# A change to a kernel

A Trainium2 kernel in Tile. Each change is traced through the code before it is run; then its result is given, and at the end why.

## The inputs

From the reference program:

~~~python
D_MODEL = 1024
BATCH = 1
SEQ = 512
DEPTH = 1
GLA_HEADS = 4
GLA_DK = 128
GLA_DV = 128
GLA_RANK = 16
GLA_TAU = 16.0
GLA_CHUNK = 64
CONV_CH = D_MODEL // 2
CONV_K = 3
SWA_Q_HEADS = 8
SWA_KV_HEADS = 2
SWA_HEAD_DIM = 64
SWA_WINDOW = 128
D_FF = 2816
FFN_CONV_K = 3
N_BRANCH = 3
EPS = 1e-6
MIX_SIZES = (
    GLA_HEADS * GLA_DK,
    GLA_HEADS * GLA_DK,
    GLA_HEADS * GLA_DV,
    GLA_HEADS * GLA_DV,
    GLA_RANK,
    CONV_CH,
    CONV_CH,
    CONV_CH,
    SWA_Q_HEADS * SWA_HEAD_DIM,
    SWA_KV_HEADS * SWA_HEAD_DIM,
    SWA_KV_HEADS * SWA_HEAD_DIM,
    N_BRANCH * D_MODEL,
)
D_IN_TOTAL = sum(MIX_SIZES)
kernel_name = 'hybrid_gla_shortconv_swa_sink_block'
_drawn_inputs = setup_inputs
def setup_inputs(seed: int = 0) -> dict:
    key = jax.random.key(seed)
    ks = jax.random.split(key, 17)
    f32 = jnp.float32
    def nrm(k, shape, scale):
        return jax.random.normal(k, shape, f32) * scale
    return {
        'x': nrm(ks[0], (BATCH, SEQ, D_MODEL), 1.0),
        'g_mix': 1.0 + nrm(ks[1], (DEPTH, D_MODEL), 0.02),
        'w_in': nrm(ks[2], (DEPTH, D_MODEL, D_IN_TOTAL), D_MODEL ** -0.5),
        'gla_w_alpha': nrm(ks[3], (DEPTH, GLA_RANK, GLA_HEADS * GLA_DK), GLA_RANK ** -0.5),
        'gla_b_alpha': nrm(ks[4], (DEPTH, GLA_HEADS * GLA_DK), 0.02),
        'gla_norm_g': 1.0 + nrm(ks[5], (DEPTH, GLA_HEADS * GLA_DV), 0.02),
        'conv_w': nrm(ks[6], (DEPTH, CONV_K, CONV_CH), CONV_K ** -0.5),
        'swa_sinks': nrm(ks[7], (DEPTH, SWA_Q_HEADS), 0.5),
        'w_gla_o': nrm(ks[8], (DEPTH, GLA_HEADS * GLA_DV, D_MODEL), (GLA_HEADS * GLA_DV) ** -0.5),
        'w_conv_o': nrm(ks[9], (DEPTH, CONV_CH, D_MODEL), CONV_CH ** -0.5),
        'w_swa_o': nrm(ks[10], (DEPTH, SWA_Q_HEADS * SWA_HEAD_DIM, D_MODEL), (SWA_Q_HEADS * SWA_HEAD_DIM) ** -0.5),
        'w_o': nrm(ks[11], (DEPTH, D_MODEL, D_MODEL), D_MODEL ** -0.5),
        'g_ffn': 1.0 + nrm(ks[12], (DEPTH, D_MODEL), 0.02),
        'w_up': nrm(ks[13], (DEPTH, D_MODEL, 2 * D_FF), D_MODEL ** -0.5),
        'ffn_conv_w': nrm(ks[14], (DEPTH, FFN_CONV_K, 2 * D_FF), FFN_CONV_K ** -0.5),
        'w_down': nrm(ks[15], (DEPTH, D_FF, D_MODEL), D_FF ** -0.5),
        'g_final': 1.0 + nrm(ks[16], (D_MODEL,), 0.02),
    }
def setup_inputs(seed=0):
    import zlib
    import numpy as np
    out = dict(_drawn_inputs(seed))
    spreads = {}
    factors = {'gla_b_alpha': 8.0,
     'gla_norm_g': 8.0,
     'swa_sinks': 34.157,
     'g_ffn': 4.452,
     'g_final': 8.157}
    for name, (base, spread) in spreads.items():
        noise = np.random.default_rng([zlib.crc32(name.encode()), seed]).standard_normal(out[name].shape)
        drawn = base * np.exp(spread * noise) if base else spread * noise
        out[name] = __import__('jax').numpy.asarray(drawn.astype(out[name].dtype))
    for name, factor in factors.items():
        out[name] = (out[name] * factor).astype(out[name].dtype)
    return out
~~~

## The kernel

This version passes the check below.

~~~python
from contextlib import ExitStack
import concourse.bass as bass
import concourse.tile as tile
from concourse import mybir
from concourse._compat import with_exitstack
F32 = mybir.dt.float32
F32R = mybir.dt.float32r
U32 = mybir.dt.uint32
AF = mybir.ActivationFunctionType
ALU = mybir.AluOpType
AX = mybir.AxisListType
P = 128
S = 512
D = 1024
NT = S // P
KT = D // P
GH = 4
SH = 8
DFF = 2816
NFF = DFF // P
EPS = 1e-6
NSLOT = 45
GAP = 5
TAU = 16.0
FGAP = 3
LAG = 5
NCONST = 6 * P
GQ, GK, GV, GR, GA = 0, 512, 1024, 1536, 2048
CX, CB, CC = 2064, 2576, 3088
SQ, SK, GT = 3600, 4112, 4368
@with_exitstack
def trunk(ctx, tc, x, g_mix, w_in, w_alpha, b_alpha, norm_g, conv_w, sinks, w_gla, w_conv, w_swa,
          w_o, g_ffn, w_up, fconv_w, w_down, g_final, consts, out):
    nc = tc.nc
    mm = nc.tensor.matmul
    pc = ctx.enter_context(tc.tile_pool(name="pc", bufs=1))
    pw = ctx.enter_context(tc.tile_pool(name="pw", bufs=2))
    ph = ctx.enter_context(tc.tile_pool(name="ph", bufs=1))
    ps = ctx.enter_context(tc.tile_pool(name="ps", bufs=8, space=bass.MemoryType.PSUM))
    small = ctx.enter_context(tc.tile_pool(name="small", bufs=4))
    def bank():
        return ps.tile([P, 512], F32, tag="b", name="bank")
    class W:
        def __init__(self):
            self.todo, self.raw, self.done, self.pieces = [], [], [], []
            self.after, self.hold = (), False
        def add(self, *loads, n=2048):
            self.todo.append((loads, n))
        def load(self):
            loads, n = self.todo[len(self.raw)]
            raw = pw.tile([P, 2048], F32, tag="raw", name="raw", bufs=3)
            for dst, src in loads:
                nc.sync.dma_start(out=dst(raw), in_=src)
            self.raw.append(raw)
        def prepare(self):
            i = len(self.done)
            n = self.todo[i][1]
            hi = pw.tile([P, 2048], F32R, tag="whi", name="whi")
            lo = pw.tile([P, 2048], F32R, tag="wlo", name="wlo")
            self.done.append((hi, lo))
            for c in range(0, n, 1024):
                self.pieces.append((i, slice(c, min(n, c + 1024))))
        def behind(self):
            stack = ExitStack()
            for ins in self.after:
                stack.enter_context(tc.issue_after(ins.ins))
            return stack
        def piece(self):
            if self.pieces and not self.hold:
                i, c = self.pieces.pop(0)
                (hi, lo), raw = self.done[i], self.raw[i]
                with self.behind():
                    nc.scalar.copy(out=hi[:, c], in_=raw[:, c])
                    nc.vector.tensor_sub(out=lo[:, c], in0=raw[:, c], in1=hi[:, c].bitcast(F32))
        def take(self, i):
            while len(self.raw) < min(i + 3, len(self.todo)):
                self.load()
            while len(self.done) < min(i + 2, len(self.todo)):
                self.prepare()
            while self.pieces and self.pieces[0][0] <= i:
                self.piece()
            return self.done[i]
    w = W()
    at = {}
    side = []
    def tick():
        w.piece()
        for task in list(side):
            if next(task, side) is side:
                side.remove(task)
    def drain():
        while side:
            tick()
    def block(name, *loads, n=2048):
        at[name] = len(w.todo)
        w.add(*loads, n=n)
    def cols(src, c0, c, k0=0, kt=KT):
        k = src[k0 * P:(k0 + kt) * P, c0:c0 + c].rearrange("(k p) c -> p k c", p=P)
        return (lambda raw: raw[:, :kt * c].rearrange("p (k c) -> p k c", c=c)), k
    for i in range(2):
        for nm, c0 in (("gq", GQ), ("gk", GK)):
            block(f"{nm}{i}", *(
                ((lambda raw, j=j: raw[:, 1024 * j:1024 * j + 1024].rearrange("p (k c) -> p k c", c=P)),
                 w_in[:, c0 + j * P:c0 + j * P + P].rearrange("(k p) c -> p k c", p=P)) for j in range(2)
            ) if nm + str(i) == "gq0" else (cols(w_in, c0 + 256 * i, 256),))
    for i in range(2):
        block(f"gv{i}", cols(w_in, GV, 512, 4 * i, 4))
    for i in range(2):
        block(f"sq{i}", cols(w_in, SQ + 256 * i, 256))
    block("skv", cols(w_in, SK, 256))
    for i in range(2):
        for nm, c0 in (("cx", CX), ("cc", CC), ("cb", CB)):
            block(f"{nm}{i}", cols(w_in, c0 + 256 * i, 256))
    for i in range(2):
        block(f"gr{i}", cols(w_in, GR, 512, 4 * i, 4))
    for j in range(4):
        for b in range(3):
            block(f"gt{j}{b}", cols(w_in, GT + b * D + 256 * j, 256))
        block(
            f"ya{j}",
            (lambda raw: raw[:, :1024].rearrange("p (k c) -> p k c", c=256),
             w_gla[:, 256 * j:256 * j + 256].rearrange("(k p) c -> p k c", p=P)),
            (lambda raw: raw[:, 1024:].rearrange("p (k c) -> p k c", c=256),
             w_conv[:, 256 * j:256 * j + 256].rearrange("(k p) c -> p k c", p=P)),
        )
        block(
            f"yb{j}",
            (lambda raw: raw[0:64, :1024].rearrange("p (k c) -> p k c", c=256),
             w_swa[0:256, 256 * j:256 * j + 256].rearrange("(k p) c -> p k c", p=64)),
            (lambda raw: raw[64:128, :1024].rearrange("p (k c) -> p k c", c=256),
             w_swa[256:512, 256 * j:256 * j + 256].rearrange("(k p) c -> p k c", p=64)),
            n=1024,
        )
    for c in range(2):
        for i in range(2):
            block(f"wo{c}{i}", cols(w_o, 512 * c, 512, 4 * i, 4))
    for i in range(NFF // 2):
        block(f"ug{i}", cols(w_up, 256 * i, 256))
        block(f"uu{i}", cols(w_up, DFF + 256 * i, 256))
    DOWN = [(0, 2)] + [(2 + 4 * i, 4) for i in range(5)]
    for c in range(2):
        for i, (k0, kt) in enumerate(DOWN):
            block(f"wd{c}{i}", cols(w_down, 512 * c, 512, k0, kt), n=512 * kt)
    def by_channel(acc, hi, lo, xh, xl, kt=KT, n=slice(0, S)):
        todo = []
        for k in range(kt):
            todo += [(hi(k), xh(k)), (hi(k), xl(k))]
        todo += [(lo(k), xh(k)) for k in range(kt)]
        for i, (a, b) in enumerate(todo):
            mm(acc[:, n], a, b[:, n], start=i == 0, stop=i == len(todo) - 1)
            if i % 12 == 11:
                tick()
    def by_token(acc, xh, xl, hi, lo, kt, start, stop):
        for k in range(kt):
            mm(acc, xh(k), hi(k), start=start and k == 0, stop=False)
            mm(acc, xl(k), hi(k), start=False, stop=False)
        for k in range(kt):
            mm(acc, xh(k), lo(k), start=False, stop=stop and k == kt - 1)
        tick()
    def split(hi, lo, src):
        nc.scalar.copy(out=hi, in_=src)
        nc.vector.tensor_sub(out=lo, in0=src, in1=hi.bitcast(F32))
    def rstd_of(ss, n, tag, log=False):
        shape = list(ss.shape)
        v = small.tile(shape, F32, tag=tag + "v", name="v")
        r = small.tile(shape, F32, tag=tag + "r", name="r")
        t = small.tile(shape, F32, tag=tag + "t", name="t")
        nc.vector.tensor_scalar(out=v, in0=ss, scalar1=1.0 / n, scalar2=EPS, op0=ALU.mult, op1=ALU.add)
        if log:
            nc.scalar.activation(out=t, in_=v, func=AF.Ln)
            nc.scalar.activation(out=r, in_=t, func=AF.Exp, scale=-0.5)
        else:
            nc.scalar.activation(out=t, in_=v, func=AF.Sqrt)
            nc.vector.reciprocal(out=r, in_=t)
        u = small.tile(shape, F32, tag=tag + "u", name="u")
        nc.vector.tensor_mul(out=u, in0=r, in1=r)
        nc.vector.tensor_mul(out=u, in0=u, in1=v)
        nc.vector.tensor_scalar(out=u, in0=u, scalar1=-0.5, scalar2=1.5, op0=ALU.mult, op1=ALU.add)
        nc.vector.tensor_mul(out=r, in0=r, in1=u)
        return r
    def rstd_1(ss, e, n, tag, log=False):
        v = small.tile([P, 1], F32, tag=tag + "v", name="v")
        r = small.tile([P, 1], F32, tag=tag + "r", name="r")
        t = small.tile([P, 1], F32, tag=tag + "t", name="t")
        if log:
            nc.scalar.activation(out=t, in_=ss, func=AF.Ln, scale=1.0 / n, bias=e[0])
            rstd_1.last = nc.scalar.activation(out=r, in_=t, func=AF.Exp, scale=-0.5)
        else:
            nc.scalar.activation(out=t, in_=ss, func=AF.Sqrt, scale=1.0 / n, bias=e[0])
            nc.vector.reciprocal(out=r, in_=t)
        nc.vector.tensor_scalar(out=v, in0=ss, scalar1=-0.5 / n, scalar2=e[1], op0=ALU.mult, op1=ALU.add)
        nc.vector.tensor_scalar(out=v, in0=v, scalar1=r, scalar2=r, op0=ALU.mult, op1=ALU.mult)
        nc.vector.tensor_scalar(out=r, in0=v, scalar1=1.5, scalar2=r, op0=ALU.add, op1=ALU.mult)
        return r
    def rstd_part(ss, n, tag):
        e = small.tile([P, 2], F32, tag=tag + "e", name="e")
        nc.vector.tensor_scalar(out=e[:, 0:1], in0=ss, scalar1=1.0 / n, scalar2=EPS, op0=ALU.mult, op1=ALU.add)
        nc.vector.tensor_scalar_mul(e[:, 1:2], e[:, 0:1], -0.5)
        return e[:, 0:1], e[:, 1:2]
    zero = pc.tile([P, 256], F32, name="zero")
    nc.vector.memset(zero, 0.0)
    idle = bank()
    def warm(n):
        for _ in range(n):
            mm(idle[:, 0:256], zero[:, 0:P], zero, start=True, stop=True)
    warm(6)
    cm_S = ExitStack()
    pS = cm_S.enter_context(tc.tile_pool(name="pS", bufs=NSLOT, side="right"))
    cm_U = ExitStack()
    pU = cm_U.enter_context(tc.tile_pool(name="pU", bufs=1))
    def slot(dt=F32, name="s"):
        return pS.tile([P, 512], dt, tag="s", name=name)
    epsc = pc.tile([P, 2], F32, name="epsc")
    nc.vector.memset(epsc[:, 0:1], EPS)
    nc.vector.memset(epsc[:, 1:2], -0.5 * EPS)
    nc.scalar.preload_act_table_set("natural_log_exp_and_others")
    cst = pc.tile([P, NCONST], F32, name="cst")
    ident, mask, dist, after, after_t, upto_t = (cst[:, i * P:(i + 1) * P] for i in range(6))
    hs = [ph.tile([P, D], F32, name=f"h{t}") for t in range(NT)]
    rows = pc.tile([64, 3, P], F32, name="rows")
    grow = pc.tile([12, P], F32, name="grow")
    def load_x(t):
        nc.sync.dma_start(out=hs[t], in_=x[t * P:(t + 1) * P, :])
    load_x(0)
    load_x(1)
    nc.sync.dma_start(out=cst[:, 0:P], in_=consts[:, 0:P])
    nc.sync.dma_start(out=grow[0:8], in_=g_mix.rearrange("(j p) -> j p", p=P))
    nc.sync.dma_start(out=grow[8:12], in_=b_alpha.rearrange("(j p) -> j p", p=P))
    first, w.todo[0] = w.todo[0], (w.todo[0][0][:1], 2048)
    w.load()
    w.prepare()
    for t in (2, 3):
        load_x(t)
    for dst, src in first[0][1:]:
        nc.sync.dma_start(out=dst(w.raw[0]), in_=src)
    w.load()
    gaw_raw = slot(name="gaw_raw")[:, 0:128].rearrange("p (k c) -> p k c", c=16)
    nc.sync.dma_start(out=gaw_raw, in_=w_in[:, GA:GA + 16].rearrange("(k p) c -> p k c", p=P))
    wa_raw = slot(name="wa_raw")[0:96]
    for i in range(6):
        nc.sync.dma_start(out=wa_raw[16 * i:16 * i + 16], in_=w_alpha)
    nc.sync.dma_start(out=cst[:, P:NCONST], in_=consts[:, P:NCONST])
    w.load()
    nc.sync.dma_start(out=rows[0:44], in_=fconv_w.rearrange("t (j p) -> j t p", p=P))
    nc.sync.dma_start(out=rows[44:48], in_=conv_w.rearrange("t (j p) -> j t p", p=P))
    ng = slot(name="ng")
    nc.sync.dma_start(out=ng, in_=norm_g[None, :].to_broadcast([P, 512]))
    sk = pc.tile([P, SH], F32, name="sk")
    nc.sync.dma_start(out=sk, in_=sinks[None, :].to_broadcast([P, SH]))
    uh = pU.tile([P, KT, S], F32R, name="uh")
    ul = pU.tile([P, KT, S], F32R, name="ul")
    def x_norm(t):
        a = [slot(name="xn") for _ in range(2)]
        sq = pS.tile([P, D], mybir.dt.bfloat16, tag="s", name="sq")
        ss = small.tile([P, 1], F32, tag="xss", name="ss")
        nc.scalar.activation(out=sq, in_=hs[t], func=AF.Square, accum_out=ss)
        r = rstd_1(ss, (epsc[:, 0:1], epsc[:, 1:2]), D, "x", log=True)
        for i in range(2):
            x_norm.last = nc.vector.tensor_scalar_mul(a[i], hs[t][:, 512 * i:512 * i + 512], r)
        return a
    def x_transpose(t, a, tps):
        for k in range(KT):
            c = 256 * (k // 4) + P * (t % 2)
            nc.tensor.transpose(tps[k % 4][:, c:c + P], a[k // 4][:, k % 4 * P:k % 4 * P + P], ident)
    def x_split(two, tps):
        c = slice(256 * two, 256 * two + 256)
        for k in range(KT):
            tp = tps[k % 4][:, k // 4 * 256:k // 4 * 256 + 256]
            hi = nc.scalar.activation(out=uh[:, k, c], in_=tp, func=AF.Copy, scale=gmix[:, k:k + 1])
            lo = nc.vector.scalar_tensor_tensor(out=ul[:, k, c], in0=tp, scalar=gmix[:, k:k + 1],
                                                in1=uh[:, k, c].bitcast(F32), op0=ALU.mult, op1=ALU.subtract)
        return hi, lo
    def uhk(k):
        return uh[:, k, :]
    def ulk(k):
        return ul[:, k, :]
    def a_tile(name, j, n=slice(0, S), acc=None):
        if name == "gq0":
            hi, lo = (a.rearrange("p (j k c) -> p j k c", j=2, c=P)[:, j] for a in w.take(at[name]))
        else:
            hi, lo = (a.rearrange("p (k j c) -> p j k c", j=2, c=P)[:, j] for a in w.take(at[name]))
        acc = acc or bank()
        by_channel(acc, lambda k: hi[:, k], lambda k: lo[:, k], uhk, ulk, n=n)
        return acc
    def b_tiles(name):
        accs = [bank() for _ in range(NT)]
        for i in range(2):
            hi, lo = (a.rearrange("p (k c) -> p k c", c=512) for a in w.take(at[f"{name}{i}"]))
            for t in range(NT):
                tok = slice(t * P, (t + 1) * P)
                by_token(accs[t], lambda k: uh[:, 4 * i + k, tok], lambda k: ul[:, 4 * i + k, tok],
                         lambda k: hi[:, k, :], lambda k: lo[:, k, :], 4, i == 0, i == 1)
                if i:
                    yield t, accs[t]
    qs, ks = [None] * GH, [None] * GH
    def got_q(h, acc):
        qs[h] = slot(name="q")
        nc.scalar.activation(out=qs[h], in_=acc, func=AF.Copy, scale=float(P) ** -0.5)
    def got_k(h, acc):
        ks[h] = slot(name="k")
        nc.vector.tensor_copy(out=ks[h], in_=acc)
    gaws = [slot(F32R, name="gaw").rearrange("p (k c) -> p k c", c=P) for _ in range(2)]
    for gaw in gaws:
        nc.gpsimd.memset(gaw.bitcast(F32), 0.0)
    halves = [slice(0, 256), slice(256, 512)]
    pieces, w.pieces = w.pieces, []
    a0, a1 = x_norm(0), x_norm(1)
    tps = [bank() for _ in range(4)]
    x_transpose(0, a0, tps)
    cwp = bank()
    nc.tensor.transpose(cwp[:, 0:12], grow, ident[0:12, 0:12])
    gmix = pc.tile([P, 12], F32, name="gmix")
    nc.vector.tensor_copy(out=gmix, in_=cwp[:, 0:12])
    ba = gmix[:, 8:12]
    x_transpose(1, a1, tps)
    w.after = x_norm.last, rstd_1.last
    w.pieces = pieces[:1]
    w.piece()
    a2 = x_norm(2)
    w.after = x_split(0, tps)
    a3 = x_norm(3)
    acc0, acc1 = bank(), bank()
    tps = [bank() for _ in range(4)]
    w.hold = True
    a_tile("gq0", 0, halves[0], acc0)
    w.hold = False
    x_transpose(2, a2, tps)
    w.pieces = pieces[1:] + w.pieces
    w.piece()
    x_transpose(3, a3, tps)
    w.after = x_split(1, tps)
    a_tile("gq0", 1, halves[0], acc1)
    a_tile("gq0", 0, halves[1], acc0)
    got_q(0, acc0)
    a_tile("gq0", 1, halves[1], acc1)
    got_q(1, acc1)
    la = [None] * GH
    def log_a():
        wa = slot(F32R, name="wa")[0:96]
        with w.behind():
            for j, gaw in enumerate(gaws):
                raw = gaw_raw[:, 4 * j:4 * j + 4]
                for i in range(3):
                    nc.scalar.copy(out=gaw[:, :, 32 * i:32 * i + 16], in_=raw)
                for i in range(3):
                    nc.vector.tensor_sub(out=gaw[:, :, 32 * i + 16:32 * i + 32], in0=raw,
                                         in1=gaw[:, :, 32 * i:32 * i + 16].bitcast(F32))
            nc.scalar.copy(out=wa, in_=wa_raw)
            nc.vector.tensor_sub(out=wa[64:96], in0=wa_raw[64:96], in1=wa[64:96].bitcast(F32))
        w.after = ()
        yield
        gap = bank()
        for k in range(KT):
            mm(gap, gaws[k // 4][:, k % 4, :], uh[:, k, :], start=k == 0, stop=False)
            mm(gap, gaws[k // 4][:, k % 4, :], ul[:, k, :], start=False, stop=k == KT - 1)
        gl = slot(F32R, name="gl")[0:96]
        nc.scalar.copy(out=gl, in_=gap[0:96])
        nc.vector.tensor_sub(out=gl[32:64], in0=gap[32:64], in1=gl[32:64].bitcast(F32))
        yield
        yield
        for h in range(GH):
            g = bank()
            mm(g, wa[:, h * P:(h + 1) * P], gl, start=True, stop=True)
            e, z = slot(name="e"), slot(name="z")
            nc.scalar.activation(out=e, in_=g, func=AF.Abs, bias=ba[:, h:h + 1])
            nc.vector.tensor_scalar(out=z, in0=g, scalar1=ba[:, h:h + 1], scalar2=0.0, op0=ALU.add, op1=ALU.min)
            nc.scalar.activation(out=e, in_=e, func=AF.Exp, scale=-1.0)
            nc.scalar.activation(out=e, in_=e, func=AF.Ln, bias=1.0)
            yield
            nc.vector.tensor_sub(out=z, in0=z, in1=e)
            la[h] = z
    def running_sums(y, n):
        s = 1
        while s < n:
            g = y.rearrange("p (g s) -> p g s", s=2 * s)
            nc.vector.tensor_add(out=g[:, :, 2 * s - 1], in0=g[:, :, 2 * s - 1], in1=g[:, :, s - 1])
            s *= 2
        s = n // 4
        while s:
            g = y.rearrange("p (n g s) -> p n g s", s=2 * s, g=n // (2 * s))
            nc.vector.tensor_add(out=g[:, :, 1:, s - 1], in0=g[:, :, 1:, s - 1], in1=g[:, :, :-1, 2 * s - 1])
            s //= 2
    ATs, qIs, kTs, decs = [None] * GH, [None] * GH, [None] * GH, [None] * GH
    def factors(h):
        hc = slice(h * P, (h + 1) * P)
        ATs[h] = slot(name="AT")
        nc.gpsimd.memset(ATs[h], 0.0)
        B = la[h]
        running_sums(B, P)
        yield
        B8 = B.rearrange("p (c i) -> p c i", i=64)
        B4 = B.rearrange("p (n i) -> p n i", i=128)
        d1, d2, d3 = slot(name="d1"), slot(name="d2"), slot(name="d3")
        v8 = d1.rearrange("p (c i) -> p c i", i=64)
        d24 = d2.rearrange("p (n i) -> p n i", i=128)
        d34 = d3.rearrange("p (n i) -> p n i", i=128)
        nc.gpsimd.tensor_sub(out=d24, in0=B4, in1=B4[:, :, 127:128].to_broadcast([P, 4, 128]))
        nc.vector.tensor_sub(out=v8, in0=B8, in1=B8[:, :, 31:32].to_broadcast([P, 8, 64]))
        nc.vector.tensor_sub(out=d34, in0=B4, in1=B4[:, :, 63:64].to_broadcast([P, 4, 128]))
        yield
        E2 = slot(name="E2")
        nc.scalar.activation(out=E2, in_=d1, func=AF.Exp, scale=-1 / TAU)
        nc.scalar.activation(out=d1, in_=d1, func=AF.Exp, scale=1 / TAU)
        nc.scalar.activation(out=d34[:, :, 64:128], in_=d34[:, :, 64:128], func=AF.Exp, scale=1 / TAU)
        nc.scalar.activation(out=d34[:, :, 0:64], in_=d34[:, :, 0:64], func=AF.Exp, scale=-1 / TAU)
        yield
        nc.scalar.activation(out=d2, in_=d2, func=AF.Exp, scale=-1 / TAU)
        nc.scalar.activation(out=B, in_=B, func=AF.Exp, scale=1 / TAU)
        while qs[h] is None or ks[h] is None:
            yield
        q4 = qs[h].rearrange("p (n i) -> p n i", i=128)
        k4 = ks[h].rearrange("p (n i) -> p n i", i=128)
        nc.vector.tensor_mul(out=d1, in0=d1, in1=qs[h])
        nc.vector.tensor_mul(out=E2, in0=E2, in1=ks[h])
        nc.vector.tensor_mul(out=d34[:, :, 64:128], in0=d34[:, :, 64:128], in1=q4[:, :, 64:128])
        nc.vector.tensor_mul(out=d34[:, :, 0:64], in0=d34[:, :, 0:64], in1=k4[:, :, 0:64])
        yield
        decs[h] = small.tile([P, 4], F32, tag="dec", name="dec")
        nc.vector.tensor_copy(out=decs[h], in_=B4[:, :, 127])
        nc.gpsimd.tensor_mul(out=d2, in0=d2, in1=ks[h])
        nc.gpsimd.tensor_mul(out=B, in0=B, in1=qs[h])
        qIs[h] = B
        for _ in range(LAG):
            yield
        aps, xps = bank(), bank()
        for n in range(NT):
            c = slice(n * P, (n + 1) * P)
            mm(aps[:, c], E2[:, c], d1[:, c], start=True, stop=True)
        for n in range(NT):
            c = slice(n * P, (n + 1) * P)
            mm(xps[64 * (n % 2):64 * (n % 2) + 64, n // 2 * P:n // 2 * P + P], d3[:, n * P:n * P + 64], d3[:, c],
               start=True, stop=True)
        yield
        AT4 = ATs[h].rearrange("p (n i) -> p n i", i=128)
        nc.vector.copy_predicated(AT4, mask.bitcast(U32)[:, None, :].to_broadcast([P, 4, P]),
                                  aps.rearrange("p (n i) -> p n i", i=128))
        for i in range(2):
            nc.scalar.copy(out=ATs[h][0:64].rearrange("p (m n i) -> p n m i", m=2, n=2)[:, i, :, 64:128],
                           in_=xps[64 * i:64 * i + 64, 0:256].rearrange("p (m i) -> p m i", m=2)[:, :, 64:128])
        kps = bank()
        for n in range(NT - 1):
            c = slice(n * P, (n + 1) * P)
            nc.tensor.transpose(kps[:, c], d2[:, c], ident)
        yield
        kTs[h] = slot(name="kT")
        nc.scalar.copy(out=kTs[h][:, 0:384], in_=kps[:, 0:384])
    def all_factors():
        for h in range(GH):
            while la[h] is None:
                yield
            side.append(factors(h))
            for _ in range(FGAP):
                yield
    side += [log_a(), all_factors()]
    tick()
    for j in range(2):
        got_k(j, a_tile("gk0", j))
    for j in range(2):
        got_q(2 + j, a_tile("gq1", j))
    for j in range(2):
        got_k(2 + j, a_tile("gk1", j))
    cwp = bank()
    for t in range(3):
        nc.tensor.transpose(cwp[:, 64 * t:64 * t + 48], rows[0:48, t, :], ident[0:48, 0:48])
    cw = pc.tile([P, 3, 48], F32, name="cw")
    nc.vector.tensor_copy(out=cw, in_=cwp[:, 0:192].rearrange("p (t j) -> p t j", t=3)[:, :, 0:48])
    vs = []
    for t, acc in b_tiles("gv"):
        v = slot(name="v")
        nc.scalar.copy(out=v, in_=acc)
        vs.append(v)
    Os = [None] * NT
    def normed(n, O):
        sq = slot(name="osq")
        nc.scalar.activation(out=sq, in_=O, func=AF.Square)
        yield
        ss = small.tile([P, GH], F32, tag="oss", name="oss")
        nc.vector.reduce_sum(ss, sq.rearrange("p (h v) -> p h v", h=GH), axis=AX.X)
        r = rstd_of(ss, P, "o", log=True)
        yield
        O4 = O.rearrange("p (h v) -> p h v", h=GH)
        nc.vector.tensor_mul(out=O4, in0=O4, in1=r[:, :, None].to_broadcast([P, GH, P]))
        nc.gpsimd.tensor_mul(out=O, in0=O, in1=ng)
        Os[n] = O
    def states():
        while None in kTs:
            yield
        St = None
        for n in range(NT):
            c = slice(n * P, (n + 1) * P)
            ops = bank()
            for h in range(GH):
                hc = slice(h * P, (h + 1) * P)
                mm(ops[:, hc], ATs[h][:, c], vs[n][:, hc], start=True, stop=n == 0)
                if n:
                    mm(ops[:, hc], qIs[h][:, c], St[:, hc], start=False, stop=True)
            if n < NT - 1:
                sps = bank()
                for h in range(GH):
                    hc = slice(h * P, (h + 1) * P)
                    mm(sps[:, hc], kTs[h][:, c], vs[n][:, hc], start=True, stop=True)
            yield
            if n < NT - 1:
                Sn = slot(name="St")
                if n == 0:
                    nc.vector.tensor_copy(out=Sn, in_=sps)
                else:
                    for h in range(GH):
                        hc = slice(h * P, (h + 1) * P)
                        nc.vector.scalar_tensor_tensor(out=Sn[:, hc], in0=St[:, hc], scalar=decs[h][:, n:n + 1],
                                                       in1=sps[:, hc], op0=ALU.mult, op1=ALU.add)
                St = Sn
            O = slot(name="O")
            nc.scalar.copy(out=O, in_=ops)
            side.append(normed(n, O))
            yield
    side.append(states())
    lower, upper = slice(0, 64), slice(64, 128)
    sqs = []
    for t in range(4):
        acc = a_tile(f"sq{t // 2}", t % 2)
        for a, b in ((lower, upper), (upper, lower)):
            q = slot(F32R, name="sq")
            nc.scalar.activation(out=q[a], in_=acc[a], func=AF.Copy, scale=0.125)
            nc.vector.scalar_tensor_tensor(out=q[b], in0=acc[a], scalar=0.125, in1=q[a].bitcast(F32),
                                           op0=ALU.mult, op1=ALU.subtract)
            sqs.append(q)
    acc = a_tile("skv", 0)
    skh, skl = ([slot(F32R, name=name) for _ in range(2)] for name in ("skh", "skl"))
    for g, a in enumerate((lower, upper)):
        for b in (lower, upper):
            nc.scalar.copy(out=skh[g][b], in_=acc[a])
        for b in (lower, upper):
            nc.vector.tensor_sub(out=skl[g][b], in0=acc[a], in1=skh[g][a].bitcast(F32))
    acc = a_tile("skv", 1)
    svT = slot(name="svT")
    nc.vector.tensor_copy(out=svT, in_=acc)
    bias = [slot(name="bias") for _ in range(2)]
    for h in range(SH):
        nc.gpsimd.tensor_scalar_mul(bias[h // 4][:, h % 4 * P:h % 4 * P + P], dist, 2.0 ** -(h + 1))
    osh = [slot(F32R, name="osh") for _ in range(4)]
    osl = [slot(F32R, name="osl") for _ in range(4)]
    sv = slot(name="sv")
    def values():
        vps = bank()
        for t in range(NT):
            c = slice(t * P, (t + 1) * P)
            nc.tensor.transpose(vps[:, c], svT[:, c], ident)
        yield
        nc.vector.tensor_copy(out=sv, in_=vps)
    none = pc.tile([P, P], F32, name="none")
    nc.gpsimd.memset(none, -1e30)
    def window(n):
        c = slice(n * P, (n + 1) * P)
        kc = slice(n * P - P, n * P + P) if n else slice(0, 256)
        cur = slice(P, 2 * P) if n else slice(0, P)
        mx = small.tile([P, SH], F32, tag="mx", name="mx")
        sb = [None] * SH
        def scores(pr):
            sps = [bank() for _ in range(2)]
            for i in range(2):
                for g in range(2):
                    rg = upper if i else lower
                    q = sqs[4 * g + 2 * pr + i]
                    s_ = sps[i][:, 256 * g:256 * g + 256]
                    mm(s_, q[:, c], skh[g][:, kc], start=True, stop=False)
                    mm(s_, q[rg, c], skl[g][rg, kc], start=False, stop=True)
            return sps
        def biased(pr, sps):
            for i in range(2):
                s = slot(name="sc")[:, 0:256].rearrange("p (g j) -> p g j", g=2)
                ps2 = sps[i].rearrange("p (g j) -> p g j", g=2)
                nc.scalar.copy(out=s, in_=ps2[:, :, cur])
                nc.vector.copy_predicated(s, after.bitcast(U32)[:, None, :].to_broadcast([P, 2, P]),
                                          ps2[:, :, 0:P] if n else none[:, None, :].to_broadcast([P, 2, P]))
                for g in range(2):
                    h = 4 * g + 2 * pr + i
                    nc.vector.tensor_tensor_reduce(out=s[:, g, :], in0=s[:, g, :],
                                                   in1=bias[g][:, h % 4 * P:h % 4 * P + P], scale=1.0, scalar=-3e38,
                                                   op0=ALU.add, op1=ALU.max, accum_out=mx[:, h:h + 1])
                    sb[h] = s[:, g, :]
        s0 = scores(0)
        yield
        s1 = scores(1)
        biased(0, s0)
        yield
        biased(1, s1)
        nm = small.tile([P, SH], F32, tag="nm", name="nm")
        nc.vector.tensor_max(out=mx, in0=mx, in1=sk)
        nc.vector.tensor_scalar_mul(nm, mx, -1.0)
        es = small.tile([P, SH], F32, tag="es", name="es")
        nc.vector.tensor_add(out=es, in0=sk, in1=nm)
        yield
        nc.scalar.activation(out=es, in_=es, func=AF.Exp)
        rs = small.tile([P, SH], F32, tag="rs", name="rs")
        for h in range(SH):
            nc.scalar.activation(out=sb[h], in_=sb[h], func=AF.Exp, bias=nm[:, h:h + 1], accum_out=rs[:, h:h + 1])
        yield
        yield
        nc.vector.tensor_add(out=rs, in0=rs, in1=es)
        nc.vector.reciprocal(out=rs, in_=rs)
        for h in range(SH):
            nc.vector.tensor_scalar_mul(sb[h], sb[h], rs[:, h:h + 1])
        yield
        kts = range(0 if n else 1, 2)
        pts, pps = {}, []
        for g in range(2):
            pps.append(bank())
            for i in range(4):
                nc.tensor.transpose(pps[g][:, i * P:(i + 1) * P], sb[4 * g + i], ident)
        yield
        for kt in kts:
            for g in range(2):
                pts[kt, g] = slot(name="pt")
                nc.vector.tensor_mul(out=pts[kt, g].rearrange("p (i q) -> p i q", i=4),
                                     in0=pps[g].rearrange("p (i q) -> p i q", i=4),
                                     in1=(upto_t if kt else after_t)[:, None, :].to_broadcast([P, 4, P]))
        yield
        ops = bank()
        for kt in kts:
            for g in range(2):
                t = n - 1 + kt
                mm(ops[64 * g:64 * g + 64, :], sv[:, t * P + 64 * g:t * P + 64 * g + 64], pts[kt, g],
                   start=kt == kts[0], stop=kt == 1)
        yield
        for i in range(4):
            split(osh[i][:, c], osl[i][:, c], ops[:, i * P:(i + 1) * P])
    def windows():
        for n in range(NT):
            side.append(window(n))
            for _ in range(GAP):
                yield
    side.append(values())
    side.append(windows())
    def conv3(acc, cwj, name):
        y = slot2(name=name)
        nc.scalar.activation(out=y, in_=acc, func=AF.Copy, scale=cw[:, 2, cwj:cwj + 1])
        nc.vector.scalar_tensor_tensor(out=y[:, 1:], in0=acc[:, :S - 1], scalar=cw[:, 1, cwj:cwj + 1],
                                       in1=y[:, 1:], op0=ALU.mult, op1=ALU.add)
        nc.vector.scalar_tensor_tensor(out=y[:, 2:], in0=acc[:, :S - 2], scalar=cw[:, 0, cwj:cwj + 1],
                                       in1=y[:, 2:], op0=ALU.mult, op1=ALU.add)
        return y
    slot2 = slot
    och, ocl = [], []
    for i in range(2):
        xs_ = []
        for j in range(2):
            acc = a_tile(f"cx{i}", j)
            a = slot(name="cx")
            nc.scalar.copy(out=a, in_=acc)
            xs_.append(a)
        ys = []
        for j in range(2):
            acc = a_tile(f"cc{i}", j)
            nc.vector.tensor_mul(out=xs_[j], in0=acc, in1=xs_[j])
            ys.append(conv3(xs_[j], 44 + 2 * i + j, "cy"))
        for j in range(2):
            acc = a_tile(f"cb{i}", j)
            nc.vector.tensor_mul(out=ys[j], in0=acc, in1=ys[j])
            hi, lo = slot(F32R, name="och"), slot(F32R, name="ocl")
            split(hi, lo, ys[j])
            och.append(hi)
            ocl.append(lo)
    ogh = [slot(F32R, name="ogh") for _ in range(4)]
    ogl = [slot(F32R, name="ogl") for _ in range(4)]
    def gated(t, acc):
        c = slice(t * P, (t + 1) * P)
        s = slot(name="sg")
        nc.scalar.activation(out=s, in_=acc, func=AF.Sigmoid)
        nc.vector.tensor_mul(out=s, in0=acc, in1=s)
        nc.vector.tensor_mul(out=s, in0=s, in1=Os[t])
        yield
        yield
        tp = bank()
        for h in range(GH):
            nc.tensor.transpose(tp[:, h * P:(h + 1) * P], s[:, h * P:(h + 1) * P], ident)
        yield
        for h in range(GH):
            split(ogh[h][:, c], ogl[h][:, c], tp[:, h * P:(h + 1) * P])
    for t, acc in b_tiles("gr"):
        side.append(gated(t, acc))
    mh, ml = [], []
    for j in range(4):
        gts = []
        for b in range(3):
            for i in range(2):
                acc = a_tile(f"gt{j}{b}", i)
                g = slot(name="g")
                nc.scalar.activation(out=g, in_=acc, func=AF.Sigmoid)
                gts.append(g)
        assert not side
        ya = [a.rearrange("p (b k c) -> p b k c", b=2, c=256) for a in w.take(at[f"ya{j}"])]
        for b, (xh, xl) in enumerate(((ogh, ogl), (och, ocl), (osh, osl))):
            if b == 2:
                yb = [a[:, :1024].rearrange("p (k c) -> p k c", c=256) for a in w.take(at[f"yb{j}"])]
            hi, lo = (ya[0][:, b], ya[1][:, b]) if b < 2 else yb
            for i in range(2):
                c = slice(i * P, (i + 1) * P)
                acc = bank()
                by_channel(acc, lambda k: hi[:, k, c], lambda k: lo[:, k, c], lambda k: xh[k], lambda k: xl[k], 4)
                g = gts[2 * b + i]
                nc.vector.tensor_mul(out=g, in0=acc, in1=g)
                m = gts[i]
                if b == 1:
                    nc.gpsimd.tensor_add(out=m, in0=m, in1=g)
                if b == 2:
                    nc.vector.tensor_add(out=m, in0=m, in1=g)
                    hi_, lo_ = slot(F32R, name="mh"), slot(F32R, name="ml")
                    split(hi_, lo_, m)
                    mh.append(hi_)
                    ml.append(lo_)
    cm_U.close()
    pU = cm_U.enter_context(tc.tile_pool(name="pU2", bufs=1))
    uh = pU.tile([P, KT, S], F32R, name="uh2")
    ul = pU.tile([P, KT, S], F32R, name="ul2")
    gf = [slot(name="gf") for _ in range(2)]
    for i in range(2):
        nc.gpsimd.dma_start(out=gf[i], in_=g_ffn[None, 512 * i:512 * i + 512].to_broadcast([P, 512]))
    he = []
    hss = [small.tile([P, 2], F32, tag="hss", name="hss") for _ in range(NT)]
    def add_to_h(t, c, acc, ss, sq):
        cc = slice(512 * c, 512 * c + 512)
        nc.vector.tensor_add(out=hs[t][:, cc], in0=acc, in1=hs[t][:, cc])
        nc.scalar.activation(out=sq, in_=hs[t][:, cc], func=AF.Square, accum_out=ss[:, c:c + 1])
    def h_norm(t):
        r = rstd_1(hss[t][:, 1:2], he[t], D, "h")
        a = [slot(name="hn") for _ in range(2)]
        for i in range(2):
            nc.vector.scalar_tensor_tensor(out=a[i], in0=hs[t][:, 512 * i:512 * i + 512], scalar=r,
                                           in1=gf[i], op0=ALU.mult, op1=ALU.mult)
        return a
    def h_split(t, a):
        for i in range(2):
            tp = bank()
            for k in range(4):
                nc.tensor.transpose(tp[:, k * P:(k + 1) * P], a[i][:, k * P:(k + 1) * P], ident)
            tp4 = tp.rearrange("p (k t) -> p k t", k=4)
            c = slice(t * P, (t + 1) * P)
            split(uh[:, 4 * i:4 * i + 4, c], ul[:, 4 * i:4 * i + 4, c], tp4)
    def wo_part(accs, c, i, t):
        hi, lo = (a.rearrange("p (k c) -> p k c", c=512) for a in w.take(at[f"wo{c}{i}"]))
        tok = slice(t * P, (t + 1) * P)
        by_token(accs[t], lambda k: mh[4 * i + k][:, tok], lambda k: ml[4 * i + k][:, tok],
                 lambda k: hi[:, k, :], lambda k: lo[:, k, :], 4, i == 0, i == 1)
    accs = [bank() for _ in range(NT)]
    for i in range(2):
        for t in range(NT):
            wo_part(accs, 0, i, t)
            if i:
                add_to_h(t, 0, accs[t], hss[t], slot(name="hsq"))
                he.append(rstd_part(hss[t][:, 0:1], D, "h"))
    accs = [bank() for _ in range(NT)]
    hn = []
    for two in range(2):
        for i in range(2):
            for t in (2 * two, 2 * two + 1):
                wo_part(accs, 1, i, t)
                if i:
                    add_to_h(t, 1, accs[t], hss[t], slot(name="hsq"))
                    hn.append(h_norm(t))
                elif two:
                    h_split(t - 2, hn[t - 2])
    first3 = [("ug0", 0), ("ug0", 1), ("uu0", 0)]
    early = []
    for i, (name, j) in enumerate(first3):
        early.append(a_tile(name, j, halves[0]))
        if i:
            h_split(1 + i, hn[1 + i])
    cm_S.close()
    cm_F = ExitStack()
    pF = cm_F.enter_context(tc.tile_pool(name="pF", bufs=1, side="right"))
    def slot2(name="s"):
        return pF.tile([P, 512], F32, tag="t", name=name, bufs=22)
    gf = pF.tile([P, D], F32, name="gf")
    nc.gpsimd.dma_start(out=gf, in_=g_final[None, :].to_broadcast([P, D]))
    def up_tile(name, j):
        if early and (name, j) in first3:
            return a_tile(name, j, halves[1], early.pop(0))
        return a_tile(name, j)
    prods = []
    xs = [None] * len(DOWN)
    def split_prods(i):
        k0, kt = DOWN[i]
        xs[i] = [[], []]
        for k in range(kt):
            for part, name in zip(xs[i], ("xh", "xl")):
                part.append(pF.tile([P, 512], F32R, tag="t", name=name, bufs=22))
            split(xs[i][0][k], xs[i][1][k], prods[k0 + k])
            yield
    for i in range(NFF // 2):
        gs = []
        if i == NFF // 2 - 1:
            side.append(split_prods(0))
        for j in range(2):
            y = conv3(up_tile(f"ug{i}", j), 2 * i + j, "yg")
            nc.scalar.activation(out=y, in_=y, func=AF.Silu)
            gs.append(y)
        for j in range(2):
            y = conv3(up_tile(f"uu{i}", j), NFF + 2 * i + j, "yu")
            p = pF.tile([P, 512], F32, name=f"p{2 * i + j}")
            nc.vector.tensor_mul(out=p, in0=y, in1=gs[j])
            prods.append(p)
    ss2 = [small.tile([P, 2], F32, tag="fss", name="fss") for _ in range(NT)]
    def down_part(accs, c, i, t):
        kt = DOWN[i][1]
        hi, lo = (a[:, :512 * kt].rearrange("p (k c) -> p k c", c=512) for a in w.take(at[f"wd{c}{i}"]))
        tok = slice(t * P, (t + 1) * P)
        by_token(accs[t], lambda k: xs[i][0][k][:, tok], lambda k: xs[i][1][k][:, tok],
                 lambda k: hi[:, k, :], lambda k: lo[:, k, :], kt, i == 0, i == len(DOWN) - 1)
    last = len(DOWN) - 1
    fe = []
    for c in range(2):
        accs = [bank() for _ in range(NT)]
        for i in range(last + 1 if c == 0 else last - 1):
            drain()
            side.append(split_prods((i + 1) % len(DOWN)))
            for t in range(NT):
                down_part(accs, c, i, t)
                if i == last:
                    add_to_h(t, 0, accs[t], ss2[t], slot2(name="fsq"))
                    fe.append(rstd_part(ss2[t][:, 0:1], D, "f"))
                    nc.gpsimd.tensor_mul(out=hs[t][:, 0:512], in0=hs[t][:, 0:512], in1=gf[:, 0:512])
    drain()
    side.append(split_prods(last))
    for two in range(2):
        for i in (last - 1, last):
            for t in (2 * two, 2 * two + 1):
                down_part(accs, 1, i, t)
                if i == last:
                    add_to_h(t, 1, accs[t], ss2[t], slot2(name="fsq"))
                    r = rstd_1(ss2[t][:, 1:2], fe[t], D, "f")
                    nc.scalar.activation(out=hs[t][:, 0:512], in_=hs[t][:, 0:512], func=AF.Copy, scale=r)
                    nc.vector.scalar_tensor_tensor(out=hs[t][:, 512:], in0=hs[t][:, 512:], scalar=r,
                                                   in1=gf[:, 512:], op0=ALU.mult, op1=ALU.mult)
                    nc.sync.dma_start(out=out[t * P:(t + 1) * P, :], in_=hs[t])
            drain()
    cm_F.close()
    cm_U.close()
_INS = ["x", "g_mix", "w_in", "gla_w_alpha", "gla_b_alpha", "gla_norm_g", "conv_w", "swa_sinks", "w_gla_o",
        "w_conv_o", "w_swa_o", "w_o", "g_ffn", "w_up", "ffn_conv_w", "w_down", "g_final"]
def _constants():
    import numpy as np
    i = np.arange(P)
    ident = np.eye(P, dtype=np.float32)
    same = (i[:, None] // 64) == (i[None, :] // 64)
    mask = ((i[:, None] <= i[None, :]) & same).astype(np.float32)
    dist = -((i[:, None] - i[None, :]) % P).astype(np.float32)
    after = (i[None, :] > i[:, None]).astype(np.float32)
    return np.concatenate([ident, mask, dist, after, after.T, 1 - after.T], axis=1).astype(np.float32)
def kernel(**inputs):
    import numpy as np
    import concourse.bacc as bacc
    from concourse.bass_utils import run_bass_kernel_spmd
    nc = bacc.Bacc("TRN2", target_bir_lowering=False, num_devices=1)
    arrays, args = {}, []
    for name in _INS + ["consts"]:
        if name == "consts":
            a = _constants()
        else:
            a = np.ascontiguousarray(inputs[name])
            if name != "g_final":
                a = a[0]
        arrays[f"in_{name}"] = a
        args.append(nc.dram_tensor(f"in_{name}", a.shape, mybir.dt.from_np(a.dtype), kind="ExternalInput").ap())
    out = nc.dram_tensor("out", (S, D), F32, kind="ExternalOutput").ap()
    with tile.TileContext(nc, schedule_with_timeline_sim=True) as tc:
        trunk(tc, *args, out)
    r = run_bass_kernel_spmd(nc, [arrays], core_ids=[0])
    return r.results[0]["out"].reshape(1, S, D)
~~~

## The check

Each version is built for the chip and then run in the instruction-level simulator with its race detector on. The run must end, and the outputs must be finite and agree with the reference within bounds. A version can fail by a data race, a semaphore race, a deadlock, NaN or inf, wrong values, a read of memory that it has not written, or a refusal by the build. The simulator fills memory that was never written with NaN and refuses most reads of bytes that still belong to an earlier tile. Tile gives a tile its slot at its first write; tiles of one tag take their slots in the order in which the code first writes them, while other ready work may be reordered; a deadlock over slots is found when the kernel is built.

## Change 1, to the kernel above

~~~diff
--- before.py
+++ after.py
@@ -19,7 +19,7 @@
 DFF = 2816
 NFF = DFF // P
 EPS = 1e-6
-NSLOT = 45
+NSLOT = 44
 GAP = 5
 TAU = 16.0
 FGAP = 3
@@ -221,6 +221,7 @@
     grow = pc.tile([12, P], F32, name="grow")
     def load_x(t):
         nc.sync.dma_start(out=hs[t], in_=x[t * P:(t + 1) * P, :])
+    squares = pc.tile([P, D], F32, name="squares")
     load_x(0)
     load_x(1)
     nc.sync.dma_start(out=cst[:, 0:P], in_=consts[:, 0:P])
@@ -251,9 +252,8 @@
     ul = pU.tile([P, KT, S], F32R, name="ul")
     def x_norm(t):
         a = [slot(name="xn") for _ in range(2)]
-        sq = pS.tile([P, D], mybir.dt.bfloat16, tag="s", name="sq")
         ss = small.tile([P, 1], F32, tag="xss", name="ss")
-        nc.scalar.activation(out=sq, in_=hs[t], func=AF.Square, accum_out=ss)
+        nc.scalar.activation(out=squares, in_=hs[t], func=AF.Square, accum_out=ss)
         r = rstd_1(ss, (epsc[:, 0:1], epsc[:, 1:2]), D, "x", log=True)
         for i in range(2):
             x_norm.last = nc.vector.tensor_scalar_mul(a[i], hs[t][:, 512 * i:512 * i + 512], r)
@@ -770,7 +770,7 @@
     cm_F = ExitStack()
     pF = cm_F.enter_context(tc.tile_pool(name="pF", bufs=1, side="right"))
     def slot2(name="s"):
-        return pF.tile([P, 512], F32, tag="t", name=name, bufs=22)
+        return pF.tile([P, 512], F32, tag="t", name=name, bufs=20)
     gf = pF.tile([P, D], F32, name="gf")
     nc.gpsimd.dma_start(out=gf, in_=g_final[None, :].to_broadcast([P, D]))
     def up_tile(name, j):
@@ -784,7 +784,7 @@
         xs[i] = [[], []]
         for k in range(kt):
             for part, name in zip(xs[i], ("xh", "xl")):
-                part.append(pF.tile([P, 512], F32R, tag="t", name=name, bufs=22))
+                part.append(pF.tile([P, 512], F32R, tag="t", name=name, bufs=20))
             split(xs[i][0][k], xs[i][1][k], prods[k0 + k])
             yield
     for i in range(NFF // 2):
~~~

### Trace

1. The diff, in order.
 - `NSLOT` goes from 45 to 44: pool `pS`, tag `s`, 2048 B a slot.
 - `squares` is added to `pc`: [128, 1024] F32, 4096 B per partition, one buffer.
 - In `x_norm` the bf16 tile `sq` (one `s` slot per call) goes, and the Square activation writes `squares`.
 - Both users of tag `t` in `pF` go from `bufs=22` to `bufs=20`.

2. Does it fit? Unchanged pools, in bytes per partition:
 - `pw`: raw 3×8192, whi 2×8192, wlo 2×8192, which is 57344.
 - `ph`: 4×4096 = 16384. `pU`: 32768.
 - `pc` without `squares`: 1024 + 3072 + 1536 + 512 + 576 + 512 plus about 128 of small tiles, near 7360.
 - `small`: 24 tags × 4 × 32 = 3072.
 - Sum: 116928.

 Before, the FFN phase had `pF` = 22×2048 + 4096 + 22×2048 = 94208 against `pS` = 92160, so the peak was 211136. Now `pS` + `squares` = 90112 + 4096 = 94208, and `pF` + `squares` = 40960 + 4096 + 45056 + 4096 = 94208. The peak is the same 211136. The Trainium skill's SBUF page gives about 208 KiB usable, 212992. It fits.

3. Is `squares` legal and ordered? ScalarE reads `hs[t]` in SBUF and writes F32 in SBUF, with `accum_out=ss` as before. Nothing reads `squares`; only `ss` is used. Four calls write the same bytes on ScalarE, and Tile tracks the write-after-write on that tile. The Trainium skill's ScalarE pages give FP32 internal compute and the accumulator as a sum of fp32 results, so the output dtype does not alter `ss`. No value changes.

4. Do 20 `t` slots suffice? The up loop holds `gs` (2) and one `yu`, plus 4 tiles from `split_prods(0)` in the last trip: about 7. Down with i=0: xs[0] 4 + xs[1] 8 = 12. Middle, i=2: 8 + 8 = 16. At i=5, c=0: 8 + 4 + one `fsq` = 13. In the tail xs[4] 8 + xs[5] 8 + `fsq` = 17. The `drain()` inside `for i` finishes xs[5] before its matmuls. 17 ≤ 20.

5. Do 44 `s` slots suffice? Number the ticks: two per `a_tile`, one per `by_token`, the explicit `tick()` being T1. `factors(0..3)` start at T6, T9, T12, T15 and end by T26. At T15: four AT, four B, 12 of d1/d2/d3/E2, q and k of two heads, `ng`: about 25. At the front, raw tiles, `gaw`, `wa` and eight `xn` are fewer, and the four `sq` are gone.

6. `states` runs from T26, `normed` to T36. At T31: AT 4, B 4, v 1, ng 1, `sqs` 8, keys 4, St 2, O 3, osq 1: 28.

7. Windows start at T35, T40, T45, T50, ten steps each. At T47 and T48 the live set is: `sqs` 8, skh/skl 4, bias 2, sv 1, O 4, osh/osl 8, which makes 27. Window 1 has `pt` 4, window 2 has `sc` 4, the first convolution half has och/ocl 4, and one `cx` is live after T47. The total is 40. At T50: 27 + 4 + 4 + 2 = 37. After T51 `sqs` and the keys are finished, which frees 12.

8. Could the mixing phase be tighter? ogh/ogl, och/ocl and osh/osl are 24, `gts` 6, mh/ml at most 8: 38. During `gr` and the first gates, O and `sg` add at most 8 to that 24, with few gates. The `wo` phase holds mh/ml 8, gf 2, hn 8 and a square. All are below 44.

9. Could first-write order still make a cycle? Each first write finds enough earlier tiles whose last accesses precede it in code order, since the count peaks near 40 of 44 and 17 of 20. A stall on a slot then waits only on earlier work. A slip of one or two in the T48 count would still leave room.

10. Could removing `sq` disturb `issue_after`? `rstd_1.last` and `x_norm.last` remain the Exp and the scaling; the weight pieces are ordered behind the same instructions, and `x_norm(2)` comes later in code. No back edge appears.

11. Weighing: no fault found. The riskiest item is tag `s` around T48, closed by the count of 40 against `NSLOT = 44`; the reuse of `squares` is closed by its having no reader and by tracked writes. A pass is forecast.

Verdict before the run: it passes the check (chance of passing: 90 in 100).

### Result

The version passed the check.

## Why change 1 passed

A near version deadlocked:

~~~text
DeadlockException: Deadlock detected!
Tile squares_96 (needed by I-138, InstActivation from kernel.py::256) is waiting for a slot of tag 'raw' of pool 'pw' (bufs=3); all of that tag's slots are held by raw_102, raw_109, raw_121.
If the tiles on a line above must be live at the same time, raise bufs= for their tag or give some of them another tag.
  line 866, in kernel: with tile.TileContext(nc, schedule_with_timeline_sim=True) as tc:
~~~

From that version to this one:

~~~diff
--- before.py
+++ after.py
@@ -20,5 +20,5 @@
 NFF = DFF // P
 EPS = 1e-6
-NSLOT = 45
+NSLOT = 44
 GAP = 5
 TAU = 16.0
@@ -222,5 +222,5 @@
     def load_x(t):
         nc.sync.dma_start(out=hs[t], in_=x[t * P:(t + 1) * P, :])
-    squares = pw.tile([P, 2 * D], F32, tag="raw", name="squares", bufs=3)
+    squares = pc.tile([P, D], F32, name="squares")
     load_x(0)
     load_x(1)
@@ -254,5 +254,5 @@
         a = [slot(name="xn") for _ in range(2)]
         ss = small.tile([P, 1], F32, tag="xss", name="ss")
-        nc.scalar.activation(out=squares[:, t % 2 * D:t % 2 * D + D], in_=hs[t], func=AF.Square, accum_out=ss)
+        nc.scalar.activation(out=squares, in_=hs[t], func=AF.Square, accum_out=ss)
         r = rstd_1(ss, (epsc[:, 0:1], epsc[:, 1:2]), D, "x", log=True)
         for i in range(2):
@@ -771,5 +771,5 @@
     pF = cm_F.enter_context(tc.tile_pool(name="pF", bufs=1, side="right"))
     def slot2(name="s"):
-        return pF.tile([P, 512], F32, tag="t", name=name, bufs=22)
+        return pF.tile([P, 512], F32, tag="t", name=name, bufs=20)
     gf = pF.tile([P, D], F32, name="gf")
     nc.gpsimd.dma_start(out=gf, in_=g_final[None, :].to_broadcast([P, D]))
@@ -785,5 +785,5 @@
         for k in range(kt):
             for part, name in zip(xs[i], ("xh", "xl")):
-                part.append(pF.tile([P, 512], F32R, tag="t", name=name, bufs=22))
+                part.append(pF.tile([P, 512], F32R, tag="t", name=name, bufs=20))
             split(xs[i][0][k], xs[i][1][k], prods[k0 + k])
             yield
~~~

`squares` is first written by the Square activation in `x_norm(0)`. `squares = pc.tile([P, D], F32, name="squares")` gives it its own tag in a `bufs=1` pool, so that write waits for no other tile.

The near version took the buffer from tag `raw`, `bufs=3`. The tile() call stood before `load_x(0)`, but a slot is given at the first write. By then three `w.load()` calls had filled the tag, and the message names them: raw_102, raw_109, raw_121.

Block 0's raw tile is read only by `w.piece()`: its first half behind `w.after = x_norm.last, rstd_1.last`, its second behind `w.after = x_split(0, tps)`. Both follow `x_norm(1)`, whose `ss` comes from a Square into the same `squares`, which has no slot while I-138 waits. The other two raw tiles are converted later in the code: block 1's pieces behind `w.after = x_split(1, tps)`, and block 2's into `whi` and `wlo` tiles, whose slots go in first-write order after block 1's. The circle is closed; the message shows the wait and its holders, the code the return edge. The rule comes from the code and the message: a tile's place among its tag's claims is that of its first write.

The move costs 4096 bytes, paid by one `s` slot and two `t` slots; the peak stays 211136 of about 212,800 bytes. By code order, tag `s` peaks at 42 of 44, in the gates at `j` = 3: 24 for og/oc/os, 12 for mh/ml, 6 `gts`. Tag `t` peaks at 17 of 20.

On a chip. No chip run of this version is shown, and a pass in the simulator leaves that open.

The trace in hindsight. The forecast was right. Steps 2 to 4 carry it: space, the unread buffer and tag `t`, whose numbers recount. Step 8 is false: "mh/ml at most 8: 38". Two pairs are made for each of four `j`, so 16 tiles finally and 12 during the last gates, giving 24 + 6 + 12 = 42. Its "wo phase holds mh/ml 8" is 16 likewise, and its "hn 8" is at most 4 at once in code order, since `h_split(0)` and `h_split(1)` come before `h_norm(2)`. Step 9's "count peaks near 40 of 44" and step 11's "count of 40" inherit this; 42 still fits. The T48 count of 40 is right as a local value. Step 9's "A slip of one or two" holds for T48: at most 42 of 44. No step says that `squares` claims a slot of its own tag, which the near run shows to matter. The pass settles the slot and space doubts for this build.

To carry over. When a scratch tile moves between pools or tags, place its first write among the tag's other first writes, and check whether the holders' last readers are ordered behind that write. When slots are cut to pay for it, recount live tiles in every phase, with lists that grow over loop trips at full length.
